# A change to a kernel

A Trainium2 kernel in Tile for eight cores. Each change is traced through the code before it is run; then its result is given, and at the end why.

## The inputs

From the reference program:

~~~python
D_MODEL = 1024
BATCH = 1
SEQ = 512
DEPTH = 2
DIFF_HEADS = 4
DIFF_HD = 64
DIFF_W = DIFF_HEADS * 2 * DIFF_HD
MLA_HEADS = 8
MLA_NOPE = 64
MLA_ROPE = 32
MLA_V = 64
MLA_QK = MLA_NOPE + MLA_ROPE
Q_LORA = 256
KV_LORA = 128
MLA_W = MLA_HEADS * MLA_V
ROPE_THETA = 10000.0
CONV_W = 512
CONV_K = 3
N_BRANCH = 3
PEER_HEADS = 8
N_KEYS = 128
N_EXPERTS = N_KEYS * N_KEYS
PEER_DQ = 256
PEER_DK = PEER_DQ // 2
K_SUB = 16
PEER_TOPK = 16
PEER_CHUNK = 128
PLE_DIM = 256
BLOCK_Q = 128
NORM_EPS = 1e-6
NEG_INF = -1e30
IN_SPLITS = (DIFF_W, DIFF_W, DIFF_W, Q_LORA, KV_LORA, MLA_ROPE, CONV_W, CONV_W, CONV_W, N_BRANCH * D_MODEL)
D_IN = 3 * DIFF_W + Q_LORA + KV_LORA + MLA_ROPE + 3 * CONV_W + N_BRANCH * D_MODEL
kernel_name = "hybrid_diffattn_mla_shortconv_peer"
~~~

The reference program's inputs, by name, type and shape, before any split over the cores:

~~~text
x: bfloat16 [1, 512, 1024]
p: bfloat16 [2, 1, 512, 256]
g_mix: bfloat16 [2, 1024]
w_in: bfloat16 [2, 1024, 6560]
g_diff_q: bfloat16 [2, 64]
g_diff_k: bfloat16 [2, 64]
lam_q1: bfloat16 [2, 64]
lam_k1: bfloat16 [2, 64]
lam_q2: bfloat16 [2, 64]
lam_k2: bfloat16 [2, 64]
g_diff_sub: bfloat16 [2, 128]
g_cq: bfloat16 [2, 256]
w_uq: bfloat16 [2, 256, 768]
g_ckv: bfloat16 [2, 128]
w_ukv: bfloat16 [2, 128, 1024]
g_mla_q: bfloat16 [2, 96]
g_mla_k: bfloat16 [2, 96]
conv_w: bfloat16 [2, 3, 512]
w_br_diff: bfloat16 [2, 512, 1024]
w_br_mla: bfloat16 [2, 512, 1024]
w_br_conv: bfloat16 [2, 512, 1024]
w_out: bfloat16 [2, 1024, 1024]
g_ffn: bfloat16 [2, 1024]
w_query: bfloat16 [2, 1024, 2048]
sub_keys: bfloat16 [2, 2, 8, 128, 128]
u_experts: bfloat16 [2, 16384, 1024]
v_experts: bfloat16 [2, 16384, 1024]
g_ple: bfloat16 [2, 1024]
w_ple_gate: bfloat16 [2, 1024, 1024]
w_ple_proj: bfloat16 [2, 256, 1024]
~~~

## The kernel

This version passes the check below. Parts that the changes do not touch are left out, as marked.

~~~python
import math
import numpy as np
import ml_dtypes
import concourse.bass as bass
from concourse import mybir
F32 = mybir.dt.float32
BF = mybir.dt.bfloat16
FH = mybir.dt.float16
I32 = mybir.dt.int32
AF = mybir.ActivationFunctionType
ALU = mybir.AluOpType
AX = mybir.AxisListType
GRP = [list(range(8))]
CORES = ("core_a", "core_b", "hbm")
NEG = -1e30
CB2 = ("mdiag", "krs", "oblk", "o96", "o128", "iobf")
LNEXP = "natural_log_exp_and_others"
def input_shard_spec():
    m = CORES
    return {
        "x": (None, None, m),
        "g_mix": (None, m), "g_ffn": (None, m), "g_ple": (None, m),
# ... lines 23 to 30 left out
def _bf(a):
    return np.ascontiguousarray(np.asarray(a, np.float32).astype(ml_dtypes.bfloat16))
# ... lines 33 to 37 left out
    bias = np.zeros((8, 128, 768), np.float32)
# ... lines 39 to 90 left out
def kernel(tc, ins, outs):
    nc = tc.nc
    V, S, P, T = nc.vector, nc.scalar, nc.gpsimd, nc.tensor
    TB = _tables()
    dr = {k: nc.inline_tensor(v, name="tb_" + k) for k, v in TB.items()}
    pid = nc.sync.partition_id()
    hid = nc.sync.snap(pid // 2) if False else pid // 2
    MM = T.matmul
    NB = [6, 5, 3]
    UB = 3
# ... lines 101 to 106 left out
    dq = nc.sync
    def ps(shape=(128, 512), dt=F32):
        return pp.tile(list(shape), dt, name="mm", tag="mm")
    def pst(shape=(128, 1024), dt=BF):
        return pt.tile(list(shape), dt, name="tr", tag="tr")
    def cload(key, shape, dt=BF, src=None):
        tl = cp.tile(shape, dt, name="c_" + key)
        dq.dma_start(out=tl[:], in_=src if src is not None else dr[key][:])
        return tl
    cb1 = cload("cb1", [128, 512])
    ident = cb1[:, 0:128]
    sm8 = cb1[0:8, 128:512].rearrange("p (a n) -> p a n", a=3)
    xin = wp.tile([128, 4, 128], BF, name="xin", tag="pin", bufs=1)
    dq.dma_start(out=xin[:], in_=ins["x"][0].rearrange("(a p) d -> p a d", p=128))
    gv = cp.tile([128, 3, 2], BF, name="gv")
    for i, k in enumerate(("g_mix", "g_ffn", "g_ple")):
        dq.dma_start(out=gv[:, i, :], in_=ins[k].rearrange("l p -> p l"), allow_slow_non_contiguous=True)
    gvf = cp.tile([128, 3, 2], F32, name="gvf")
    V.tensor_copy(gvf[:], gv[:])
    ones = cp.tile([128, 128], BF, name="ones")
    V.memset(ones[:], 1.0)
    eps = cp.tile([128, 1], F32, name="eps")
    V.memset(eps[:], 1e-6)
    eps96 = cp.tile([128, 1], F32, name="eps96")
    V.memset(eps96[:], 96e-6)
    tc.keep_in_program_order(S.preload_act_table_set(LNEXP))
    x32 = hp.tile([128, 512], F32, name="x32")
    def load_a(l):
        w = {}
        win = ins["w_in"][l].rearrange("(k p) c -> p k c", p=128)
        wa = wp.tile([128, 8, 256], BF, name="wa")
        wqkv = wp.tile([128, 8, 3, 128], BF, name="wqkv")
        offs = (1536, 2976, 1952, 2464)
        for j in (0, 1):
            dq.dma_start(out=wa[:, :, j * 64:(j + 1) * 64], in_=win[:, :, bass.ds(pid * 64 + offs[j], 64)])
        for j in range(3):
            dq.dma_start(out=wqkv[:, :, j, :], in_=win[:, :, bass.ds(hid * 128 + j * 512, 128)])
        for j in (2, 3):
            dq.dma_start(out=wa[:, :, j * 64:(j + 1) * 64], in_=win[:, :, bass.ds(pid * 64 + offs[j], 64)])
        w["wa"], w["wqkv"] = wa, wqkv
        return w
    def load_b(l, w):
        wu = wp.tile([128, 4, 128], BF, name="wu")
        wkn = wp.tile([128, 2, 128], BF, name="wkn")
        wvv = wp.tile([128, 2, 64], BF, name="wvv")
        P.memset(wkn[:, :, 64:128], 0.0)
        uq = ins["w_uq"][l].rearrange("(r p) m -> p r m", p=64)
        ukv = ins["w_ukv"][l].rearrange("(r p) m -> p r m", p=64)
        for o in (0, 64):
            dq.dma_start(out=wkn[o:o + 64, :, 0:64], in_=ukv[:, :, 0:64])
            dq.dma_start(out=wu[o:o + 64, :, 0:96], in_=uq)
            dq.dma_start(out=wvv[o:o + 64, :, :], in_=ukv[:, :, 64:128])
        P.tensor_copy(wu[:, :, 96:112], wu[:, :, 80:96])
        P.tensor_copy(wu[:, :, 112:128], wu[:, :, 64:80])
        w["wu"], w["wkn"], w["wvv"] = wu, wkn, wvv
        win = ins["w_in"][l].rearrange("(k p) c -> p k c", p=128)
        wg = wp.tile([128, 8, 3, 128], BF, name="wg")
        for b in range(3):
            dq.dma_start(out=wg[:, :, b, :], in_=win[:, :, bass.ds(pid * 128 + 3488 + b * 1024, 128)])
        w["wg"] = wg
    def load_c(l, w):
        wbd = wp.tile([128, 4, 128], BF, name="wbd")
        dq.dma_start(out=wbd[:], in_=ins["w_br_diff"][l].rearrange("(h p) d -> p h d", p=128))
        wbm = wp.tile([128, 4, 128], BF, name="wbm")
        dq.dma_start(out=wbm[:], in_=ins["w_br_mla"][l].rearrange("(p j) d -> p j d", j=4))
        wbc = wp.tile([128, 4, 128], BF, name="wbc")
        dq.dma_start(out=wbc[:], in_=ins["w_br_conv"][l].rearrange("(p j) d -> p j d", j=4))
        w["wbd"], w["wbm"], w["wbc"] = wbd, wbm, wbc
        wo = wp.tile([128, 8, 128], BF, name="wo")
        dq.dma_start(out=wo[:], in_=ins["w_out"][l].rearrange("(k p) d -> p k d", p=128))
        w["wo"] = wo
        wqy = wp.tile([128, 8, 256], BF, name="wqy")
        dq.dma_start(out=wqy[:], in_=ins["w_query"][l].rearrange("(k p) d -> p k d", p=128))
        w["wqy"] = wqy
        sk = wp.tile([128, 2, 128], BF, name="sk")
        dq.dma_start(out=sk[:], in_=ins["sub_keys"][l, :, 0].rearrange("a n d -> n a d"))
        w["sk"] = sk
    def load_ple(l, w):
        wpr = wp.tile([128, 2, 128], BF, name="wpr")
        dq.dma_start(out=wpr[:], in_=ins["w_ple_proj"][l].rearrange("(k p) d -> p k d", p=128))
        pin = wp.tile([128, 4, 256], BF, name="pin", tag="pin", bufs=1)
        dq.dma_start(out=pin[:], in_=ins["p"][l, 0].rearrange("(a p) f -> p a f", p=128))
        wpg = wp.tile([128, 8, 128], BF, name="wpg", tag="wpg", bufs=1)
        dq.dma_start(out=wpg[:], in_=ins["w_ple_gate"][l].rearrange("(k p) d -> p k d", p=128))
        w["wpg"], w["wpr"], w["pin"] = wpg, wpr, pin
    LI = [0.8 - 0.6 * math.exp(-0.3 * l) for l in range(2)]
    def load_gains():
        g8 = cp.tile([128, 2, 8], BF, name="g8")
        P.memset(g8[:].bitcast(F32) if False else g8[:], 0.0)
        gl = lambda k: ins[k].rearrange("l d -> d l").unsqueeze(2)
        for m in range(2):
            for j, k in enumerate(("g_diff_q", "g_diff_k")):
                dq.dma_start(out=g8[64 * m:64 * m + 64, :, j:j + 1], in_=gl(k), allow_slow_non_contiguous=True)
        for j, k in enumerate(("g_mla_q", "g_mla_k")):
            for d0, s0, n in ((0, 0, 96), (96, 80, 16), (112, 64, 16)):
                dq.dma_start(out=g8[d0:d0 + n, :, 2 + j:3 + j], in_=gl(k)[s0:s0 + n], allow_slow_non_contiguous=True)
        dq.dma_start(out=g8[:, :, 4:5], in_=gl("g_diff_sub"), allow_slow_non_contiguous=True)
        for l in range(2):
            dq.dma_start(out=g8[64:128, l, 5:8], in_=ins["conv_w"][l].rearrange("k p -> p k"), allow_slow_non_contiguous=True)
        gf = cp.tile([128, 2, 8], F32, name="gf")
        P.tensor_copy(gf[:], g8[:])
        for l in range(2):
            P.tensor_scalar(gf[:, l, 4:5], gf[:, l, 4:5], 1.0 - LI[l], None, op0=ALU.mult)
        P.tensor_scalar(gf[:, :, 3:4], gf[:, :, 3:4], 96.0 ** 0.5, None, op0=ALU.mult)
        lq = wp.tile([128, 4, 2, 64], BF, name="lq", tag="wpg", bufs=1)
        for i, k in enumerate(("lam_q1", "lam_k1", "lam_q2", "lam_k2")):
            dq.dma_start(out=lq[:, i], in_=ins[k][:].unsqueeze(0).to_broadcast([128, 2, 64]))
        lp = hp.tile([128, 2, 2, 64], F32, name="lp", tag="prj", bufs=1)
        lqv = lq[:].rearrange("p (a b) l f -> p a b l f", a=2)
        for a in range(2):
            P.tensor_tensor(lp[:, a], lqv[:, a, 0], lqv[:, a, 1], op=ALU.mult)
        ls = cp.tile([128, 2, 2], F32, name="ls")
        V.tensor_reduce(ls[:], lp[:], axis=AX.X, op=ALU.add)
        le = cp.tile([128, 2, 2], F32, name="le")
        S.activation(le[:], ls[:], AF.Exp)
        nlam = cp.tile([128, 2], F32, name="nlam")
        P.tensor_tensor(nlam[:], le[:, 1], le[:, 0], op=ALU.subtract)
        for l in range(2):
            P.tensor_scalar(nlam[:, l:l + 1], nlam[:, l:l + 1], -LI[l], None, op0=ALU.add)
        return gf, nlam
    def load_gc():
        gc = cp.tile([64, 2, 8], BF, name="gc")
        P.memset(gc[:], 1.0)
        for l in range(2):
            dq.dma_start(out=gc[:, l, 0:4], in_=ins["g_cq"][l].rearrange("(r p) -> p r", p=64), allow_slow_non_contiguous=True)
            dq.dma_start(out=gc[:, l, 4:6], in_=ins["g_ckv"][l].rearrange("(r p) -> p r", p=64), allow_slow_non_contiguous=True)
        gcs = cp.tile([64, 2, 8], F32, name="gcs")
        P.tensor_tensor(gcs[:], gc[:], sel8.unsqueeze(1).to_broadcast([64, 2, 8]), op=ALU.mult)
        gcc = cp.tile([64, 2], F32, name="gcc")
        V.tensor_reduce(gcc[:], gcs[:], axis=AX.X, op=ALU.add)
        return gcc
    def sumsend(ap, sq, np_, nm):
        p1 = ps()
        MM(p1[0:1, :], lhsT=ones[0:np_, 0:1], rhs=sq[:], start=True, stop=True)
        ss = ap.tile([1, 2, 512], BF, name="ss_" + nm, tag="ss", bufs=1)
        S.activation(ss[:, 0], p1[0:1, :], AF.Copy)
        V.tensor_tensor(ss[:, 1], p1[0:1, :], ss[:, 0], op=ALU.subtract)
        return ss
    def summed(lhs, s8, np_):
        p2 = ps()
        for h in range(2):
            MM(p2[0:np_, :], lhsT=lhs, rhs=s8[:, h, :], start=(h == 0), stop=(h == 1))
        return p2
    def gather_norm(ap, l, which, nm, tr=False, dst=None, mid=None):
        xg = ap.tile([128, 512], FH, name="xg_" + nm, tag="b5", bufs=NB[0])
        V.tensor_scalar(xg[:], x32[:], gvf[:, which, l:l + 1], None, op0=ALU.mult)
        sq = ap.tile([128, 512], BF, name="sq_" + nm, tag="b5", bufs=NB[0])
        S.activation(sq[:], x32[:], AF.Square)
        ss = sumsend(ap, sq, 128, nm)
        XG = dst if dst is not None else hp.tile([128, 8, 512], FH, name="H")
        s8 = ap.tile([8, 2, 512], BF, name="s8_" + nm, tag="s8", bufs=1)
        with tc.collective(replica_groups=GRP, shared_outs=[XG[:], s8[:]], sems=2) as cc:
            i0 = cc.remote_dma_broadcast_einops(XG[:], xg[:], remote_sem=cc.sems[0], repeat="R p t -> S p R t")
            i1 = cc.remote_dma_broadcast_einops(s8[:], ss[:], remote_sem=cc.sems[1], repeat="R p h t -> S (R p) h t")
            cc.wait_inc(cc.sems[0], i0, acquire=[XG[:]])
            cc.wait_inc(cc.sems[1], i1, acquire=[s8[:]])
        if mid is not None:
            mid()
# ... lines 265 to 268 left out
    def rstd(ap, p, np_, nm, cols=512, out=None, e=1e-6):
        ln = ap.tile([128, cols], F32, name="rl_" + nm, tag="f5", bufs=NB[1])
        S.activation(ln[0:np_, :], p, AF.Ln, bias=(eps if e == 1e-6 else eps96)[0:np_, :])
        r = out if out is not None else ap.tile([128, cols], F32, name="rr_" + nm, tag="r5", bufs=NB[2])
        S.activation(r[0:np_, :], ln[0:np_, :], AF.Exp, scale=-0.5)
        return r
    def rstd_t(ap, s8, col, nm):
        pt4 = ps()
        for a in range(4):
            for h in range(2):
                MM(pt4[:, a:a + 1], lhsT=s8[:, h, a * 128:(a + 1) * 128], rhs=col, start=(h == 0), stop=(h == 1))
        rt = ap.tile([128, 4], F32, name="rt_" + nm)
        S.activation(rt[:], pt4[:, 0:4], AF.Ln, bias=eps[:])
        S.activation(rt[:], rt[:], AF.Exp, scale=-0.5)
        return rt
    ust, VEs = {}, {}
    def u_load(l, e):
        if e < 16:
            ust[l, e] = wp.tile([128, 1024], BF, name="ust", bufs=UB)
            dq.dma_start(out=ust[l, e][:], in_=ins["u_experts"][l, e * 128:(e + 1) * 128, :])
    def v_load(l, e):
        if e == 0:
            VEs[l] = cp.tile([128, 16, 1024], BF, name="VE")
        dq.dma_start(out=VEs[l][:, e, :], in_=ins["v_experts"][l, e * 128:(e + 1) * 128, :])
    def ut_tile(l, e):
        ptr = pst((128, 8, 128))
        for k in range(8):
            T.transpose(ptr[:, k, :], ust[l, e][:, k * 128:(k + 1) * 128], ident)
        if e % 2 == 0:
            V.tensor_copy(UT[:, :, e * 128:(e + 1) * 128], ptr[:])
        else:
            S.activation(UT[:, :, e * 128:(e + 1) * 128], ptr[:], AF.Copy)
        u_load(l, e + UB)
# ... lines 302 to 309 left out
    cb2 = cload("cb2", [128, 768])
    mdiag, krs, oblk, o96, o128, iobf = [cb2[:, i * 128:(i + 1) * 128] for i in range(6)]
    bias = cload("cbias", [128, 768], src=dr["cbias"][bass.ds(pid, 1)].rearrange("o p f -> (o p) f"))
    gfa, nlama = load_gains()
    cf = cload("cf", [128, 640], F32)
# ... lines 315 to 318 left out
    TC = 8
    iob = cp.tile([128, 128, TC], BF, name="iob")
    P.tensor_copy(iob[:], iobf.unsqueeze(2).to_broadcast([128, 128, TC]))
    ekey = cp.tile([128, 200], I32, name="ekey")
    P.memset(ekey[:], 0)
    UT = cp.tile([128, 8, 2048], BF, name="UT")
    for e in range(UB):
        u_load(0, e)
    for l in range(2):
        gf, nlam = gfa[:, l, :], nlama[:, l:l + 1]
        with tc.sbuf_pool(name="pa%d" % l, bufs=1, reuse_waits="tile") as ap:
            NB[:] = [6, 5, 3]
            f5 = lambda nm, np_=128, cols=512: ap.tile([np_, cols], F32, name=nm, tag="f5", bufs=NB[1])
            b5 = lambda nm, np_=128, cols=512, dt=BF: ap.tile([np_, cols], dt, name=nm, tag="b5", bufs=NB[0])
            c5 = lambda nm, np_=128, cols=512, dt=FH: ap.tile([np_, cols], dt, name=nm, tag="c5", bufs=3)
            H, r, rT = gather_norm(ap, l, 0, "a", tr=True)
            wa, wqkv = w["wa"], w["wqkv"]
            msa = tc.manual_schedule(engines={mybir.EngineType.DVE, mybir.EngineType.Activation, mybir.EngineType.Pool}); msa.__enter__()
            def proj(lhs):
                p = ps()
                for k in range(8):
                    MM(p[:], lhsT=lhs(k), rhs=H[:, k, :], start=(k == 0), stop=(k == 7))
                return p
# ... lines 342 to 352 left out
            CT = ap.tile([128, 8, 512], FH, name="CT", tag="XG", bufs=1)
            cs8 = ap.tile([8, 2, 512], BF, name="cs8", tag="s8", bufs=1)
            with tc.collective(replica_groups=GRP, shared_outs=[CT[:], cs8[:]], sems=2) as cc:
                i0 = cc.remote_dma_broadcast_einops(CT[:], cT[:], remote_sem=cc.sems[0], repeat="R p t -> S p R t")
                i1 = cc.remote_dma_broadcast_einops(cs8[:], css[:], remote_sem=cc.sems[1], repeat="R p h t -> S (R p) h t")
                cc.wait_inc(cc.sems[0], i0, acquire=[CT[:]])
                cc.wait_inc(cc.sems[1], i1, acquire=[cs8[:]])
            cx = ap.tile([128, 512], F32, name="cx")
            V.tensor_tensor(cx[64:128, :], pA[64:128, :], r[64:128, :], op=ALU.mult)
# ... lines 362 to 366 left out
            t1 = ap.tile([128, 2, 128], F32, name="t1", tag="f5", bufs=NB[1])
            V.tensor_scalar(t1[:], pqv[:, :, 0, :], sel[:, 0:1], None, op0=ALU.mult)
            qs = ap.tile([128, 2, 128], F32, name="qs", tag="f5", bufs=NB[1])
# ... lines 370 to 384 left out
            pB = proj(lambda k: wa[:, k, 128:256])
            pn2 = ps()
            MM(pn2[:], lhsT=oblk, rhs=ksq[:], start=True, stop=True)
            vd = ap.tile([128, 4, 128], FH, name="vd")
# ... lines 389 to 392 left out
            u = ap.tile([128, 514], F32, name="u")
            P.memset(u[64:128, 0:2], 0.0)
            V.tensor_tensor(u[64:128, 2:514], pB[64:128, :], cx[64:128, :], op=ALU.mult)
            kn = ap.tile([128, 512], FH, name="kn")
            V.scalar_tensor_tensor(kn[:], kr_[:], gf[:, 1:2], rk[:], op0=ALU.mult, op1=ALU.mult)
            cbs = f5("cbs")
            V.tensor_tensor(cbs[64:128, :], pB[0:64, :], r[0:64, :], op=ALU.mult)
            RK = ap.tile([128, 512], F32, name="RK")
# ... lines 401 to 409 left out
            zzq = b5("zzq")
            S.activation(zzq[:], pmq[:], AF.Square)
            qg = f5("qg")
            V.scalar_tensor_tensor(qg[:], pmq[:], gf[:, 2:3], cs, op0=ALU.mult, op1=ALU.mult)
            zk = f5("zk")
            V.tensor_tensor(zk[:], pmk[:], RK[:], op=ALU.mult)
            zzk = b5("zzk")
            S.activation(zzk[:], zk[:], AF.Square)
            sc = 0.125
            nm = ap.tile([128, 4], F32, name="nm")
            zs = ap.tile([128, 4], F32, name="zs")
            nms = ap.tile([128, 4], F32, name="nms")
            el = ap.tile([128, 2, 256], FH, name="el")
            eh = ap.tile([128, 2, 512], FH, name="eh")
            dsc = {}
            def dscore(m):
                r0, r1 = 64 * m, 64 * m + 64
                p = ps()
                MM(p[:, 0:256], lhsT=ident, rhs=bias[:, 0:256], start=True, stop=False)
                MM(p[:, 0:256], lhsT=qn[r0:r1, 0:128], rhs=kn[r0:r1, 0:256], start=False, stop=True)
                ph = ps()
                MM(ph[:], lhsT=ident, rhs=bias[:, 256:768], start=True, stop=False)
                MM(ph[:], lhsT=qn[r0:r1, 128:256], rhs=kn[r0:r1, :], start=False, stop=True)
                dsc[m] = (p, ph)
            def dmax(m):
                p, ph = dsc[m]
                V.tensor_reduce(nm[:, m:m + 1], p[:, 0:256], axis=AX.X, op=ALU.max, negate=True)
                V.tensor_scalar(nms[:, m:m + 1], nm[:, m:m + 1], sc, None, op0=ALU.mult)
                V.tensor_reduce(nm[:, 2 + m:3 + m], ph[:], axis=AX.X, op=ALU.max, negate=True)
                V.tensor_scalar(nms[:, 2 + m:3 + m], nm[:, 2 + m:3 + m], sc, None, op0=ALU.mult)
            def dexp(m):
                p, ph = dsc[m]
                S.activation(el[:, m, :], p[:, 0:256], AF.Exp, bias=nms[:, m:m + 1], scale=sc, accum_out=zs[:, m:m + 1])
                S.activation(eh[:, m, :], ph[:], AF.Exp, bias=nms[:, 2 + m:3 + m], scale=sc, accum_out=zs[:, 2 + m:3 + m])
            dscore(0)
            pz = ps()
            MM(pz[0:96, :], lhsT=o96[:, 0:96], rhs=zzk[:], start=True, stop=True)
            rrk = rstd(ap, pz[0:96, :], 96, "mk", e=96e-6)
            kg = f5("kg")
            V.scalar_tensor_tensor(kg[:], zk[:], gf[:, 3:4], cs, op0=ALU.mult, op1=ALU.mult)
            V.tensor_tensor(kg[64:96, :], kg[64:96, :], kg[96:128, :], op=ALU.add)
            V.tensor_tensor(qg[64:96, :], qg[64:96, :], qg[96:128, :], op=ALU.add)
            rcT = rstd_t(ap, cs8, sm8[:, 1, 0:1], "cq")
            rvT = rstd_t(ap, cs8, sm8[:, 2, 0:1], "cv")
# ... lines 454 to 458 left out
            kh = ap.tile([96, 2, 512], FH, name="kh")
            qh = ap.tile([96, 2, 512], FH, name="qh")
            S.activation(qh[:, 0, :], qg[0:96, :], AF.Copy)
            P.tensor_tensor(qh[:, 1, :], qg[0:96, :], qh[:, 0, :], op=ALU.subtract)
            S.activation(kh[:, 0, :], kq[:], AF.Copy)
            dmax(0)
            V.tensor_tensor(kh[:, 1, :], kq[:], kh[:, 0, :], op=ALU.subtract)
            dexp(0)
            dscore(1)
            fq = ap.tile([128, 4], F32, name="fq")
# ... lines 469 to 479 left out
            cw = gf[:, 5:8]
            ys = [f5("y%d" % i) for i in range(3)]
            ut_tile(l, 0)
            mnm = ap.tile([128, 4], F32, name="mnm")
            mzs = ap.tile([128, 4], F32, name="mzs")
            mn2 = ap.tile([128, 4], F32, name="mn2")
            em = ap.tile([128, 4, 512], FH, name="em", tag="E4", bufs=1)
            mrz = ap.tile([128, 4], F32, name="mrz")
            mdg = ap.tile([128, 4, 128], FH, name="mdg")
            mp = {}
            def mscore(b):
                pm = mp[b] = ps()
                n = 128 * (b + 1)
                for x, y in ((0, 0), (1, 0), (0, 1)):
                    MM(pm[:, 0:n], lhsT=qh[:, x, b * 128:(b + 1) * 128], rhs=kh[:, y, 0:n], start=(x + y == 0), stop=False)
                MM(pm[:, n - 128:n], lhsT=ident, rhs=mdiag, start=False, stop=True)
            def mexp(b):
                pm, n = mp[b], 128 * (b + 1)
                V.tensor_reduce(mnm[:, b:b + 1], pm[:, 0:n], axis=AX.X, op=ALU.max, negate=True)
                V.tensor_tensor(mn2[:, b:b + 1], mnm[:, b:b + 1], fq[:, b:b + 1], op=ALU.mult)
                S.activation(em[:, b, 0:n], pm[:, 0:n], AF.Exp, bias=mn2[:, b:b + 1], scale=fq[:, b:b + 1], accum_out=mzs[:, b:b + 1])
            def mdiagz(b):
                V.reciprocal(mrz[:, b:b + 1], mzs[:, b:b + 1])
                V.tensor_scalar(mdg[:, b, :], ident, mrz[:, b:b + 1], None, op0=ALU.mult)
# ... lines 504 to 509 left out
            rz = ap.tile([128, 4], F32, name="rz")
# ... lines 511 to 513 left out
            dg = ap.tile([128, 4, 128], FH, name="dg")
# ... lines 515 to 526 left out
            vm = ap.tile([128, 4, 64], FH, name="vm")
# ... lines 528 to 535 left out
            mt = ap.tile([128, 10, 128], FH, name="mt")
# ... lines 537 to 539 left out
            at = ap.tile([128, 6, 128], FH, name="at")
            V.tensor_copy(at[:, 0:2, :], pa[:, 0:2, :])
            V.tensor_copy(at[:, 2:6, :], pb[:])
            ut_tile(l, 1)
# ... lines 544 to 548 left out
            YM = ap.tile([128, 4, 512], FH, name="YM", tag="E4", bufs=1)
            with tc.collective(replica_groups=GRP, shared_outs=[YM[:]], sems=1) as cc:
                i2 = cc.remote_dma_broadcast_einops(YM[:], ym[:], remote_sem=cc.sems[0], repeat="R (i j) t -> S (R i) j t", sizes={"j": 4})
                cc.wait_inc(cc.sems[0], i2, acquire=[YM[:]])
            po = ps()
            for kb in range(2):
# ... lines 555 to 557 left out
            osq = b5("osq", cols=256)
            S.activation(osq[:], po[:, 0:256], AF.Square)
            for i in range(3):
                S.activation(ys[i][64:128, :], u[64:128, i:i + 512], AF.Copy, scale=cw[64:128, i:i + 1])
            P.tensor_tensor(ys[0][64:128, :], ys[0][64:128, :], ys[1][64:128, :], op=ALU.add)
            P.tensor_tensor(ys[0][64:128, :], ys[0][64:128, :], ys[2][64:128, :], op=ALU.add)
            yc = ap.tile([128, 512], FH, name="yc")
            P.tensor_tensor(yc[64:128, :], ys[0][64:128, :], cbs[64:128, :], op=ALU.mult)
            ut_tile(l, 2)
# ... lines 567 to 571 left out
            YD = ap.tile([128, 2, 8, 128], FH, name="YD")
            YC = ap.tile([128, 4, 512], FH, name="YC")
            with tc.collective(replica_groups=GRP, shared_outs=[YD[:], YC[:]], sems=2) as cc:
                i0 = cc.remote_dma_broadcast_einops(YD[:], yd[:].rearrange("p (b t) -> p b t", b=2), remote_sem=cc.sems[0], repeat="R p b t -> S p b R t")
                i1 = cc.remote_dma_broadcast_einops(YC[:], yc[64:128, :], remote_sem=cc.sems[1], repeat="R (i j) t -> S (R i) j t", sizes={"j": 4})
                cc.wait_inc(cc.sems[0], i0, acquire=[YD[:]])
                cc.wait_inc(cc.sems[1], i1, acquire=[YC[:]])
            gs = ap.tile([128, 3, 512], FH, name="gs")
            for b in range(3):
                pg = proj(lambda k: w["wg"][:, k, b, :])
                ge = f5("ge")
                V.tensor_tensor(ge[:], pg[:], r[:], op=ALU.mult)
                V.tensor_scalar(ge[:], ge[:], -80.0, None, op0=ALU.max)
                S.activation(ge[:], ge[:], AF.Exp, scale=-1.0)
                S.activation(ge[:], ge[:], AF.Ln, bias=1.0)
                S.activation(gs[:, b, :], ge[:], AF.Exp, scale=-1.0)
            YDv = YD[:].rearrange("p b (h s) t -> p h b s t", s=2)
            m0, m1, m2 = f5("m0"), f5("m1"), f5("m2")
            pbm = ps()
            for j in range(4):
                MM(pbm[:], lhsT=w["wbm"][:, j, :], rhs=YM[:, j, :], start=(j == 0), stop=(j == 3))
            V.tensor_tensor(m1[:], gs[:, 1, :], pbm[:], op=ALU.mult)
            pbd = ps()
            for h in range(4):
# ... lines 596 to 604 left out
            MX = ap.tile([128, 8, 512], FH, name="MX", tag="XG", bufs=1)
            with tc.collective(replica_groups=GRP, shared_outs=[MX[:]], sems=1) as cc:
                i0 = cc.remote_dma_broadcast_einops(MX[:], mx[:], remote_sem=cc.sems[0], repeat="R p t -> S p R t")
                cc.wait_inc(cc.sems[0], i0, acquire=[MX[:]])
            for e in range(3, 10):
                ut_tile(l, e)
# ... lines 611 to 616 left out
        skT = wp.tile([128, 2, 128], BF, name="skT")
        prj = hp.tile([128, 512], BF, name="prj", tag="prj", bufs=1)
        def fill_b():
# ... lines 620 to 623 left out
            for e in range(10, 16):
                ut_tile(l, e)
                if e == 11:
                    ptr = pst((128, 8, 128))
                    for a in range(4):
                        for f in range(2):
                            T.transpose(ptr[:, f * 4 + a, :], w["pin"][:, a, f * 128:(f + 1) * 128], ident)
                    pTt = ap.tile([128, 2, 512], BF, name="pTt", tag="q2", bufs=1)
                    S.activation(pTt[:].rearrange("p f t -> p (f t)"), ptr[:].rearrange("p a t -> p (a t)"), AF.Copy)
                    ppj = ps()
                    for f in range(2):
                        MM(ppj[:], lhsT=w["wpr"][:, f, :], rhs=pTt[:, f, :], start=(f == 0), stop=(f == 1))
                    S.activation(prj[:], ppj[:], AF.Copy)
        load_ple(l, w)
        with tc.sbuf_pool(name="pb%d" % l, bufs=1, reuse_waits="tile") as ap:
            NB[:] = [2, 1, 1]
            XB, r = gather_norm(ap, l, 1, "b", mid=fill_b, dst=ap.tile([128, 8, 512], FH, name="XB", tag="snd", bufs=2))
            H = hp.tile([128, 8, 512], FH, name="H")
            for e in range(16):
                v_load(l, e)
            qT = ap.tile([128, 2, 512], FH, name="qT", tag="q2", bufs=1)
            r16 = ap.tile([128, 512], FH, name="r16")
            S.activation(r16[:], r[:], AF.Copy)
            for k in range(8):
                V.tensor_tensor(H[:, k, :], XB[:, k, :], r16[:], op=ALU.mult)
            AT = ap.tile([128, 2, 16, 8, 32], FH, name="AT")
            def u_tile(e):
                pu = ps()
                for k in range(8):
                    MM(pu[:], lhsT=UT[:, k, e * 128:(e + 1) * 128], rhs=H[:, k, :], start=(k == 0), stop=(k == 7))
                S.activation(AT[:, :, e].rearrange("p h r t -> p r h t"), pu[:].rearrange("p (r h t) -> p r h t", r=8, h=2), AF.Gelu)
# ... lines 655 to 659 left out
            se = ap.tile([128, 4, 2, 128], I32, name="se", tag="e4", bufs=1)
# ... lines 661 to 667 left out
            for e in range(7):
                u_tile(e)
            sef = se[:].bitcast(F32)
            TT = ap.tile([128, 2, 2, 4, 16], F32, name="TT")
            for tt in range(4):
                for a in range(2):
                    o = TT[:, a, 0, tt, :]
                    V.max(o[:, 0:8], sef[:, tt, a, :])
                    s2 = ap.tile([128, 128], F32, name="s2", bufs=2)
                    V.match_replace(s2[:], o[:, 0:8], sef[:, tt, a, :], -3e38)
                    V.max(o[:, 8:16], s2[:])
            ids = ap.tile([128, 2, 64], I32, name="ids")
# ... lines 680 to 683 left out
            cand = ap.tile([128, 2, 4, 50], F32, name="cand")
# ... lines 685 to 696 left out
            bst = ap.tile([128, 4, 16], F32, name="bst")
            for tt in range(4):
                V.max(bst[:, tt, 0:8], cand[:, 0, tt, :])
                s3 = ap.tile([128, 50], F32, name="s3", bufs=2)
                V.match_replace(s3[:], bst[:, tt, 0:8], cand[:, 0, tt, :], -3e38)
                V.max(bst[:, tt, 8:16], s3[:])
            msk = ap.tile([128, 4, 50], F32, name="msk")
            V.tensor_tensor(msk[:], cand[:, 0], bst[:, :, 15:16].to_broadcast([128, 4, 50]), op=ALU.is_ge)
            dlt = ap.tile([128, 4, 50], F32, name="dlt")
# ... lines 706 to 708 left out
            idi = ap.tile([128, 200], I32, name="idi")
            V.tensor_scalar(idi[:], cand[:, 1].rearrange("p t n -> p (t n)"), 65536.0, None, op0=ALU.mult)
            V.tensor_tensor(idi[:], idi[:], ekey[:], op=ALU.bitwise_or)
            key = ap.tile([128, 4, 50], F32, name="key")
            V.tensor_tensor(key[:].rearrange("p t n -> p (t n)"), idi[:].bitcast(F32), msk[:].rearrange("p t n -> p (t n)"), op=ALU.mult)
            kv = ap.tile([128, 4, 16], F32, name="kv")
            for tt in range(4):
                V.max(kv[:, tt, 0:8], key[:, tt, :])
                s3 = ap.tile([128, 50], F32, name="s3", bufs=2)
# ... lines 718 to 720 left out
            ix = ap.tile([128, 2, 64], I32, name="ix")
            V.tensor_scalar(ix[:, 0, :], kvf.bitcast(I32), 23, None, op0=ALU.logical_shift_right)
            V.tensor_scalar(ix[:, 1, :], kvf.bitcast(I32), 16, 127, op0=ALU.logical_shift_right, op1=ALU.bitwise_and)
            sp = ap.tile([128, 4, 3, 16], BF, name="sp")
# ... lines 725 to 727 left out
            zg = ap.tile([128, 4], F32, name="zg")
            V.tensor_reduce(zg[:], gvw, axis=AX.X, op=ALU.add)
            rg = ap.tile([128, 4], F32, name="rg")
# ... lines 731 to 735 left out
            sps = ap.tile([48, 8, 64], BF, name="sps")
            V.tensor_copy(sps[:].rearrange("p s t -> p (s t)"), ptr[0:48, 0:512])
            spr = ap.tile([128, 3, 64], BF, name="spr")
            with tc.collective(replica_groups=GRP, shared_outs=[spr[:]], sems=1) as cc:
                i0 = cc.remote_dma_broadcast_einops(spr[:], sps[:], remote_sem=cc.sems[0], rearrange="R (c k) S t -> S (R k) c t", sizes={"c": 3})
                cc.wait_inc(cc.sems[0], i0, acquire=[spr[:]])
            for e in range(7, 8):
                u_tile(e)
            Gr = ap.tile([128, 2, 8, 16, 32], FH, name="Gr")
            for hf in range(2):
                Gs = ap.tile([128, 8, 16, 32], FH, name="Gs", tag="snd", bufs=2)
                Gv = Gs[:].rearrange("p s i t -> p t (s i)")
                for c2 in range(32 // TC):
                    t0 = hf * 32 + c2 * TC
                    o2 = ap.tile([128, 128, TC], BF, name="o2", bufs=2)
                    o1 = ap.tile([128, 128, TC], BF, name="o1", bufs=2)
# ... lines 752 to 761 left out
                    u_tile(8 + hf * (32 // TC) + c2)
                with tc.collective(replica_groups=GRP, shared_outs=[Gr[:, hf]], sems=1) as cc:
                    i0 = cc.remote_dma_broadcast_einops(Gr[:, hf].rearrange("p r i t -> p r (i t)"), Gs[:].rearrange("p s i t -> p s (i t)"),
                                                        remote_sem=cc.sems[0], rearrange="R p S f -> S p R f")
                    cc.wait_inc(cc.sems[0], i0, acquire=[Gr[:, hf]])
            tc.keep_in_program_order(S.preload_act_table_set(LNEXP))
            if l == 0:
                wn = load_a(1)
                load_b(1, wn)
                load_c(1, wn)
                for e in range(UB):
                    u_load(1, e)
            def v_half(hf, lo, hi, Os):
                for dt in range(lo, hi):
                    pvv = ps()
                    for e in range(16):
                        MM(pvv[:, 0:256], lhsT=VEs[l][:, e, dt * 128:(dt + 1) * 128], rhs=AT[:, hf, e].rearrange("p r t -> p (r t)"), start=(e == 0), stop=(e == 15))
                    if dt % 2 == 0:
                        V.tensor_copy(Os[:, dt, :], pvv[:, 0:256])
                    else:
                        S.activation(Os[:, dt, :], pvv[:, 0:256], AF.Copy)
            def v_send(hf, Os):
                Or = ap.tile([128, 8, 256], FH, name="Or", tag="e4", bufs=1)
                with tc.collective(replica_groups=GRP, shared_outs=[Or[:]], sems=1) as cc:
                    i0 = cc.remote_dma_broadcast_einops(Or[:], Os[:], remote_sem=cc.sems[0], rearrange="R p S f -> S p R f")
                    cc.wait_inc(cc.sems[0], i0, acquire=[Or[:]])
                return Or
            def v_add(hf, Or):
                prs = ps()
                for r_ in range(8):
                    MM(prs[:, 0:256], lhsT=ident, rhs=Or[:, r_, :], start=(r_ == 0), stop=(r_ == 7))
                xv = x32[:].rearrange("p (r h t) -> p h r t", r=8, h=2)[:, hf]
                V.tensor_tensor(xv, xv, prs[:, 0:256].rearrange("p (r t) -> p r t", r=8), op=ALU.add)
# ... lines 795 to 797 left out
            Os0 = ap.tile([128, 8, 256], FH, name="Os", tag="snd", bufs=2)
            v_half(0, 0, 8, Os0)
            Or0 = v_send(0, Os0)
            Os1 = ap.tile([128, 8, 256], FH, name="Os", tag="snd", bufs=2)
# ... lines 802 to 805 left out
        with tc.sbuf_pool(name="pc%d" % l, bufs=1, reuse_waits="tile") as ap:
# ... lines 807 to 811 left out
            ge = ap.tile([128, 512], F32, name="gep", tag="f5", bufs=NB[1])
# ... lines 813 to 821 left out
            else:
                xo = ap.tile([128, 512], BF, name="xo")
# ... lines 824 to 827 left out
                xt = ap.tile([128, 4, 128], BF, name="xt")
                V.tensor_copy(xt[:].rearrange("p a d -> p (a d)"), ptr[:, 0:512])
                XO = ap.tile([128, 4, 1024], BF, name="XO")
                with tc.collective(replica_groups=GRP, shared_outs=[XO[:]], sems=1) as cc:
                    i0 = cc.remote_dma_broadcast_einops(XO[:], xt[:], remote_sem=cc.sems[0], repeat="R p a d -> S p a (R d)")
                    cc.wait_inc(cc.sems[0], i0, acquire=[XO[:]])
                ov = outs[0][0].rearrange("(a p) d -> p a d", p=128)
                for a in range(4):
# ... lines 836 to 840 left out
~~~

## The check

Each version is built for the chip and then run in the instruction-level simulator with its race detector on. The run must end, and the outputs must be finite and agree with the reference within bounds. A version can fail by a data race, a semaphore race, a deadlock, NaN or inf, wrong values, a read of memory that it has not written, or a refusal by the build. The simulator fills memory that was never written with NaN and refuses most reads of bytes that still belong to an earlier tile. Tile gives a tile its slot at its first write; tiles of one tag take their slots in the order in which the code first writes them, while other ready work may be reordered; a deadlock over slots is found when the kernel is built. The race detector takes semaphore waits and drains, with what follows from them, as order. Queue order serves between TensorE's matmuls and transposes, except in the row-tile case below; on another engine it does not order a compute instruction's write after an earlier compute instruction's read, whatever the distance. It also counts as data races, when nothing orders them, two engines on one PSUM bank and 32-partition quadrant, reads included; two matmuls from different row tiles of one tiling mode into one bank and quadrant; and two Pool instructions in which different Q7 cores both read or both write the same 16 partitions, the cores being counted from each operand's start partition. A wait on an engine's compute instruction covers its earlier compute instructions. Most reads of SBUF or PSUM bytes last written under another tensor's name are refused, padding included.

## Change 1, to the kernel above

~~~diff
--- before.py
+++ after.py
@@ -97,7 +97,7 @@
     hid = nc.sync.snap(pid // 2) if False else pid // 2
     MM = T.matmul
     NB = [6, 5, 3]
-    UB = 3
+    UB = 5
     ms_cm = tc.manual_schedule(engines={mybir.EngineType.PE, mybir.EngineType.SP}); ms_cm.__enter__()
     cp_cm = tc.sbuf_pool(name="cp", bufs=1); cp = cp_cm.__enter__()
     wp_cm = tc.sbuf_pool(name="wp", bufs=1); wp = wp_cm.__enter__()
@@ -139,11 +139,13 @@
         offs = (1536, 2976, 1952, 2464)
         for j in (0, 1):
             dq.dma_start(out=wa[:, :, j * 64:(j + 1) * 64], in_=win[:, :, bass.ds(pid * 64 + offs[j], 64)])
-        for j in range(3):
-            dq.dma_start(out=wqkv[:, :, j, :], in_=win[:, :, bass.ds(hid * 128 + j * 512, 128)])
-        for j in (2, 3):
-            dq.dma_start(out=wa[:, :, j * 64:(j + 1) * 64], in_=win[:, :, bass.ds(pid * 64 + offs[j], 64)])
         w["wa"], w["wqkv"] = wa, wqkv
+        def rest():
+            for j in range(3):
+                dq.dma_start(out=wqkv[:, :, j, :], in_=win[:, :, bass.ds(hid * 128 + j * 512, 128)])
+            for j in (2, 3):
+                dq.dma_start(out=wa[:, :, j * 64:(j + 1) * 64], in_=win[:, :, bass.ds(pid * 64 + offs[j], 64)])
+        w["rest"] = rest
         return w
     def load_b(l, w):
         wu = wp.tile([128, 4, 128], BF, name="wu")
@@ -307,16 +309,17 @@
     csel = cload("csel", [128, 10], F32, src=dr["csel"][bass.ds(pid, 1)].rearrange("o p f -> (o p) f"))
     sel, sel8 = csel[:, 0:2], csel[0:64, 2:10]
     gcc = load_gc()
+    gfa, nlama = load_gains()
     cb2 = cload("cb2", [128, 768])
     mdiag, krs, oblk, o96, o128, iobf = [cb2[:, i * 128:(i + 1) * 128] for i in range(6)]
     bias = cload("cbias", [128, 768], src=dr["cbias"][bass.ds(pid, 1)].rearrange("o p f -> (o p) f"))
-    gfa, nlama = load_gains()
+    w["rest"]()
     cf = cload("cf", [128, 640], F32)
     cs = cf[:, 0:512]
     iota7 = cf[:, 512:640].bitcast(I32)
     load_b(0, w)
     load_c(0, w)
-    TC = 8
+    TC = 4
     iob = cp.tile([128, 128, TC], BF, name="iob")
     P.tensor_copy(iob[:], iobf.unsqueeze(2).to_broadcast([128, 128, TC]))
     ekey = cp.tile([128, 200], I32, name="ekey")
@@ -327,7 +330,7 @@
     for l in range(2):
         gf, nlam = gfa[:, l, :], nlama[:, l:l + 1]
         with tc.sbuf_pool(name="pa%d" % l, bufs=1, reuse_waits="tile") as ap:
-            NB[:] = [6, 5, 3]
+            NB[:] = [6, 8, 3]
             f5 = lambda nm, np_=128, cols=512: ap.tile([np_, cols], F32, name=nm, tag="f5", bufs=NB[1])
             b5 = lambda nm, np_=128, cols=512, dt=BF: ap.tile([np_, cols], dt, name=nm, tag="b5", bufs=NB[0])
             c5 = lambda nm, np_=128, cols=512, dt=FH: ap.tile([np_, cols], dt, name=nm, tag="c5", bufs=3)
@@ -382,7 +385,6 @@
             ksq = b5("ksq")
             S.activation(ksq[:], kr_[:], AF.Square)
             rq = rstd(ap, pn[:, 0:256], 128, "q", 256)
-            pB = proj(lambda k: wa[:, k, 128:256])
             pn2 = ps()
             MM(pn2[:], lhsT=oblk, rhs=ksq[:], start=True, stop=True)
             vd = ap.tile([128, 4, 128], FH, name="vd")
@@ -390,13 +392,8 @@
             qn = c5("qn", cols=256)
             V.scalar_tensor_tensor(qn[:], qsf, gf[:, 0:1], rq[:], op0=ALU.mult, op1=ALU.mult)
             rk = rstd(ap, pn2[:], 128, "k")
-            u = ap.tile([128, 514], F32, name="u")
-            P.memset(u[64:128, 0:2], 0.0)
-            V.tensor_tensor(u[64:128, 2:514], pB[64:128, :], cx[64:128, :], op=ALU.mult)
             kn = ap.tile([128, 512], FH, name="kn")
             V.scalar_tensor_tensor(kn[:], kr_[:], gf[:, 1:2], rk[:], op0=ALU.mult, op1=ALU.mult)
-            cbs = f5("cbs")
-            V.tensor_tensor(cbs[64:128, :], pB[0:64, :], r[0:64, :], op=ALU.mult)
             RK = ap.tile([128, 512], F32, name="RK")
             P.memset(RK[64:128, :], 1.0)
             pmk = ps()
@@ -407,14 +404,15 @@
             pmq = ps()
             for c in range(4):
                 MM(pmq[:], lhsT=w["wu"][:, c, :], rhs=CT[:, c, :], start=(c == 0), stop=(c == 3))
+            zk = f5("zk")
+            V.tensor_tensor(zk[:], pmk[:], RK[:], op=ALU.mult)
+            zzk = b5("zzk")
+            S.activation(zzk[:], zk[:], AF.Square)
             zzq = b5("zzq")
             S.activation(zzq[:], pmq[:], AF.Square)
             qg = f5("qg")
             V.scalar_tensor_tensor(qg[:], pmq[:], gf[:, 2:3], cs, op0=ALU.mult, op1=ALU.mult)
-            zk = f5("zk")
-            V.tensor_tensor(zk[:], pmk[:], RK[:], op=ALU.mult)
-            zzk = b5("zzk")
-            S.activation(zzk[:], zk[:], AF.Square)
+            pB = proj(lambda k: wa[:, k, 128:256])
             sc = 0.125
             nm = ap.tile([128, 4], F32, name="nm")
             zs = ap.tile([128, 4], F32, name="zs")
@@ -442,6 +440,14 @@
                 S.activation(el[:, m, :], p[:, 0:256], AF.Exp, bias=nms[:, m:m + 1], scale=sc, accum_out=zs[:, m:m + 1])
                 S.activation(eh[:, m, :], ph[:], AF.Exp, bias=nms[:, 2 + m:3 + m], scale=sc, accum_out=zs[:, 2 + m:3 + m])
             dscore(0)
+            ut_tile(l, 0)
+            u = ap.tile([128, 514], F32, name="u")
+            P.memset(u[64:128, 0:2], 0.0)
+            V.tensor_tensor(u[64:128, 2:514], pB[64:128, :], cx[64:128, :], op=ALU.mult)
+            cw = gf[:, 5:8]
+            ys = [f5("y%d" % i) for i in range(3)]
+            for i in range(3):
+                S.activation(ys[i][64:128, :], u[64:128, i:i + 512], AF.Copy, scale=cw[64:128, i:i + 1])
             pz = ps()
             MM(pz[0:96, :], lhsT=o96[:, 0:96], rhs=zzk[:], start=True, stop=True)
             rrk = rstd(ap, pz[0:96, :], 96, "mk", e=96e-6)
@@ -449,6 +455,8 @@
             V.scalar_tensor_tensor(kg[:], zk[:], gf[:, 3:4], cs, op0=ALU.mult, op1=ALU.mult)
             V.tensor_tensor(kg[64:96, :], kg[64:96, :], kg[96:128, :], op=ALU.add)
             V.tensor_tensor(qg[64:96, :], qg[64:96, :], qg[96:128, :], op=ALU.add)
+            cbs = f5("cbs")
+            V.tensor_tensor(cbs[64:128, :], pB[0:64, :], r[0:64, :], op=ALU.mult)
             rcT = rstd_t(ap, cs8, sm8[:, 1, 0:1], "cq")
             rvT = rstd_t(ap, cs8, sm8[:, 2, 0:1], "cv")
             pzq = ps()
@@ -461,8 +469,16 @@
             S.activation(qh[:, 0, :], qg[0:96, :], AF.Copy)
             P.tensor_tensor(qh[:, 1, :], qg[0:96, :], qh[:, 0, :], op=ALU.subtract)
             S.activation(kh[:, 0, :], kq[:], AF.Copy)
+            V.tensor_tensor(kh[:, 1, :], kq[:], kh[:, 0, :], op=ALU.subtract)
             dmax(0)
-            V.tensor_tensor(kh[:, 1, :], kq[:], kh[:, 0, :], op=ALU.subtract)
+            P.tensor_tensor(ys[0][64:128, :], ys[0][64:128, :], ys[1][64:128, :], op=ALU.add)
+            P.tensor_tensor(ys[0][64:128, :], ys[0][64:128, :], ys[2][64:128, :], op=ALU.add)
+            yc = ap.tile([128, 512], FH, name="yc")
+            P.tensor_tensor(yc[64:128, :], ys[0][64:128, :], cbs[64:128, :], op=ALU.mult)
+            YC = ap.tile([128, 4, 512], FH, name="YC")
+            with tc.collective(replica_groups=GRP, shared_outs=[YC[:]], sems=1) as cc:
+                i1 = cc.remote_dma_broadcast_einops(YC[:], yc[64:128, :], remote_sem=cc.sems[0], repeat="R (i j) t -> S (R i) j t", sizes={"j": 4})
+                cc.wait_inc(cc.sems[0], i1, acquire=[YC[:]])
             dexp(0)
             dscore(1)
             fq = ap.tile([128, 4], F32, name="fq")
@@ -477,9 +493,6 @@
             for a in range(4):
                 for c in range(2):
                     MM(pmv[:, a, :], lhsT=CT[:, 4 + c, a * 128:(a + 1) * 128], rhs=w["wvv"][:, c, :], start=(c == 0), stop=(c == 1))
-            cw = gf[:, 5:8]
-            ys = [f5("y%d" % i) for i in range(3)]
-            ut_tile(l, 0)
             mnm = ap.tile([128, 4], F32, name="mnm")
             mzs = ap.tile([128, 4], F32, name="mzs")
             mn2 = ap.tile([128, 4], F32, name="mn2")
@@ -507,6 +520,8 @@
             mexp(2)
             mscore(1)
             mscore(0)
+            ut_tile(l, 1)
+            ut_tile(l, 2)
             rz = ap.tile([128, 4], F32, name="rz")
             V.reciprocal(rz[:], zs[:])
             V.tensor_scalar(rz[:, 1:2], rz[:, 1:2], nlam, None, op0=ALU.mult)
@@ -540,7 +555,6 @@
             at = ap.tile([128, 6, 128], FH, name="at")
             V.tensor_copy(at[:, 0:2, :], pa[:, 0:2, :])
             V.tensor_copy(at[:, 2:6, :], pb[:])
-            ut_tile(l, 1)
             pmo = ps()
             for n_, (kb, o, nb) in enumerate(((0, 0, 4), (1, 4, 3), (2, 7, 2), (3, 9, 1))):
                 MM(pmo[0:64, kb * 128:512], lhsT=vm[:, kb, :], rhs=mt[:, o:o + nb, :], start=(n_ == 0), stop=(n_ == 3))
@@ -550,6 +564,18 @@
             with tc.collective(replica_groups=GRP, shared_outs=[YM[:]], sems=1) as cc:
                 i2 = cc.remote_dma_broadcast_einops(YM[:], ym[:], remote_sem=cc.sems[0], repeat="R (i j) t -> S (R i) j t", sizes={"j": 4})
                 cc.wait_inc(cc.sems[0], i2, acquire=[YM[:]])
+            gs = ap.tile([128, 3, 512], FH, name="gs")
+            ge = [f5("ge%d" % i) for i in range(3)]
+            def gate_a(b):
+                pg = proj(lambda k: w["wg"][:, k, b, :])
+                V.tensor_tensor(ge[b][:], pg[:], r[:], op=ALU.mult)
+                V.tensor_scalar(ge[b][:], ge[b][:], -80.0, None, op0=ALU.max)
+            def gate_b(b):
+                S.activation(ge[b][:], ge[b][:], AF.Exp, scale=-1.0)
+                S.activation(ge[b][:], ge[b][:], AF.Ln, bias=1.0)
+                S.activation(gs[:, b, :], ge[b][:], AF.Exp, scale=-1.0)
+            gate_a(1)
+            gate_b(1)
             po = ps()
             for kb in range(2):
                 MM(po[:, 0:128], lhsT=vd[:, kb, :], rhs=at[:, kb, :], start=(kb == 0), stop=(kb == 1))
@@ -557,40 +583,29 @@
                 MM(po[:, 128:256], lhsT=vd[:, kb, :], rhs=at[:, 2 + kb, :], start=(kb == 0), stop=(kb == 3))
             osq = b5("osq", cols=256)
             S.activation(osq[:], po[:, 0:256], AF.Square)
-            for i in range(3):
-                S.activation(ys[i][64:128, :], u[64:128, i:i + 512], AF.Copy, scale=cw[64:128, i:i + 1])
-            P.tensor_tensor(ys[0][64:128, :], ys[0][64:128, :], ys[1][64:128, :], op=ALU.add)
-            P.tensor_tensor(ys[0][64:128, :], ys[0][64:128, :], ys[2][64:128, :], op=ALU.add)
-            yc = ap.tile([128, 512], FH, name="yc")
-            P.tensor_tensor(yc[64:128, :], ys[0][64:128, :], cbs[64:128, :], op=ALU.mult)
-            ut_tile(l, 2)
+            gate_a(0)
             pon = ps()
             MM(pon[:, 0:256], lhsT=o128, rhs=osq[:], start=True, stop=True)
             ro = rstd(ap, pon[:, 0:256], 128, "o", 256)
             yd = c5("yd", cols=256)
             V.scalar_tensor_tensor(yd[:], po[:, 0:256], gf[:, 4:5], ro[:], op0=ALU.mult, op1=ALU.mult)
             YD = ap.tile([128, 2, 8, 128], FH, name="YD")
-            YC = ap.tile([128, 4, 512], FH, name="YC")
-            with tc.collective(replica_groups=GRP, shared_outs=[YD[:], YC[:]], sems=2) as cc:
+            with tc.collective(replica_groups=GRP, shared_outs=[YD[:]], sems=1) as cc:
                 i0 = cc.remote_dma_broadcast_einops(YD[:], yd[:].rearrange("p (b t) -> p b t", b=2), remote_sem=cc.sems[0], repeat="R p b t -> S p b R t")
-                i1 = cc.remote_dma_broadcast_einops(YC[:], yc[64:128, :], remote_sem=cc.sems[1], repeat="R (i j) t -> S (R i) j t", sizes={"j": 4})
                 cc.wait_inc(cc.sems[0], i0, acquire=[YD[:]])
-                cc.wait_inc(cc.sems[1], i1, acquire=[YC[:]])
-            gs = ap.tile([128, 3, 512], FH, name="gs")
-            for b in range(3):
-                pg = proj(lambda k: w["wg"][:, k, b, :])
-                ge = f5("ge")
-                V.tensor_tensor(ge[:], pg[:], r[:], op=ALU.mult)
-                V.tensor_scalar(ge[:], ge[:], -80.0, None, op0=ALU.max)
-                S.activation(ge[:], ge[:], AF.Exp, scale=-1.0)
-                S.activation(ge[:], ge[:], AF.Ln, bias=1.0)
-                S.activation(gs[:, b, :], ge[:], AF.Exp, scale=-1.0)
+            gate_b(0)
+            gate_a(2)
+            gate_b(2)
+            for e in range(3, 6):
+                ut_tile(l, e)
             YDv = YD[:].rearrange("p b (h s) t -> p h b s t", s=2)
             m0, m1, m2 = f5("m0"), f5("m1"), f5("m2")
             pbm = ps()
             for j in range(4):
                 MM(pbm[:], lhsT=w["wbm"][:, j, :], rhs=YM[:, j, :], start=(j == 0), stop=(j == 3))
             V.tensor_tensor(m1[:], gs[:, 1, :], pbm[:], op=ALU.mult)
+            for e in range(6, 8):
+                ut_tile(l, e)
             pbd = ps()
             for h in range(4):
                 MM(pbd[:], lhsT=w["wbd"][:, h, :], rhs=YDv[:, h], start=(h == 0), stop=(h == 3))
@@ -606,7 +621,7 @@
             with tc.collective(replica_groups=GRP, shared_outs=[MX[:]], sems=1) as cc:
                 i0 = cc.remote_dma_broadcast_einops(MX[:], mx[:], remote_sem=cc.sems[0], repeat="R p t -> S p R t")
                 cc.wait_inc(cc.sems[0], i0, acquire=[MX[:]])
-            for e in range(3, 10):
+            for e in range(8, 16):
                 ut_tile(l, e)
             pw = ps()
             for k in range(8):
@@ -621,19 +636,16 @@
             for a in range(2):
                 T.transpose(ptr[:, a, :], w["sk"][:, a, :], ident)
             V.tensor_copy(skT[:], ptr[:, 0:2, :])
-            for e in range(10, 16):
-                ut_tile(l, e)
-                if e == 11:
-                    ptr = pst((128, 8, 128))
-                    for a in range(4):
-                        for f in range(2):
-                            T.transpose(ptr[:, f * 4 + a, :], w["pin"][:, a, f * 128:(f + 1) * 128], ident)
-                    pTt = ap.tile([128, 2, 512], BF, name="pTt", tag="q2", bufs=1)
-                    S.activation(pTt[:].rearrange("p f t -> p (f t)"), ptr[:].rearrange("p a t -> p (a t)"), AF.Copy)
-                    ppj = ps()
-                    for f in range(2):
-                        MM(ppj[:], lhsT=w["wpr"][:, f, :], rhs=pTt[:, f, :], start=(f == 0), stop=(f == 1))
-                    S.activation(prj[:], ppj[:], AF.Copy)
+            ptr = pst((128, 8, 128))
+            for a in range(4):
+                for f in range(2):
+                    T.transpose(ptr[:, f * 4 + a, :], w["pin"][:, a, f * 128:(f + 1) * 128], ident)
+            pTt = ap.tile([128, 2, 512], BF, name="pTt", tag="q2", bufs=1)
+            S.activation(pTt[:].rearrange("p f t -> p (f t)"), ptr[:].rearrange("p a t -> p (a t)"), AF.Copy)
+            ppj = ps()
+            for f in range(2):
+                MM(ppj[:], lhsT=w["wpr"][:, f, :], rhs=pTt[:, f, :], start=(f == 0), stop=(f == 1))
+            S.activation(prj[:], ppj[:], AF.Copy)
         load_ple(l, w)
         with tc.sbuf_pool(name="pb%d" % l, bufs=1, reuse_waits="tile") as ap:
             NB[:] = [2, 1, 1]
@@ -645,7 +657,7 @@
             r16 = ap.tile([128, 512], FH, name="r16")
             S.activation(r16[:], r[:], AF.Copy)
             for k in range(8):
-                V.tensor_tensor(H[:, k, :], XB[:, k, :], r16[:], op=ALU.mult)
+                (P if k in (4, 7) else V).tensor_tensor(H[:, k, :], XB[:, k, :], r16[:], op=ALU.mult)
             AT = ap.tile([128, 2, 16, 8, 32], FH, name="AT")
             def u_tile(e):
                 pu = ps()
@@ -665,7 +677,7 @@
                     MM(pss[:, q, :], lhsT=qT[:, a, tt * 128:(tt + 1) * 128], rhs=skT[:, a, :], start=True, stop=True)
                 V.scalar_tensor_tensor(se[:, 2 * t2:2 * t2 + 2].rearrange("p a b n -> p (a b) n"), pss[:].bitcast(I32), -128,
                                        iota7[:].unsqueeze(1).to_broadcast([128, 4, 128]), op0=ALU.bitwise_and, op1=ALU.bitwise_or)
-            for e in range(7):
+            for e in range(8):
                 u_tile(e)
             sef = se[:].bitcast(F32)
             TT = ap.tile([128, 2, 2, 4, 16], F32, name="TT")
@@ -739,8 +751,9 @@
             with tc.collective(replica_groups=GRP, shared_outs=[spr[:]], sems=1) as cc:
                 i0 = cc.remote_dma_broadcast_einops(spr[:], sps[:], remote_sem=cc.sems[0], rearrange="R (c k) S t -> S (R k) c t", sizes={"c": 3})
                 cc.wait_inc(cc.sems[0], i0, acquire=[spr[:]])
-            for e in range(7, 8):
+            for e in range(8, 10):
                 u_tile(e)
+            un = [10]
             Gr = ap.tile([128, 2, 8, 16, 32], FH, name="Gr")
             for hf in range(2):
                 Gs = ap.tile([128, 8, 16, 32], FH, name="Gs", tag="snd", bufs=2)
@@ -759,7 +772,9 @@
                             MM(pg[:, t, :], lhsT=o2[:, :, g4 * 4 + t], rhs=o1[:, :, g4 * 4 + t], start=True, stop=True)
                         tq = c2 * TC + g4 * 4
                         S.activation(Gv[:, tq:tq + 4, :], pg[:], AF.Copy)
-                    u_tile(8 + hf * (32 // TC) + c2)
+                    if c2 % 2 == 1 and un[0] < 16:
+                        u_tile(un[0])
+                        un[0] += 1
                 with tc.collective(replica_groups=GRP, shared_outs=[Gr[:, hf]], sems=1) as cc:
                     i0 = cc.remote_dma_broadcast_einops(Gr[:, hf].rearrange("p r i t -> p r (i t)"), Gs[:].rearrange("p s i t -> p s (i t)"),
                                                         remote_sem=cc.sems[0], rearrange="R p S f -> S p R f")
@@ -767,6 +782,7 @@
             tc.keep_in_program_order(S.preload_act_table_set(LNEXP))
             if l == 0:
                 wn = load_a(1)
+                wn["rest"]()
                 load_b(1, wn)
                 load_c(1, wn)
                 for e in range(UB):
~~~

### Trace

1. Hunks in order.
   - UB 3→5: `ust` slots.
   - `load_a`: the wqkv DMAs and the second half of wa move into `rest()`.
   - `load_gains` moves ahead of cb2, `rest()` is called after cbias, and TC goes 8→4.
   - NB[1] 5→8: tag f5.
   - pB moves below pmq; u and cbs move down; zk moves ahead of zzq.
   - `ut_tile(l, 0)`, u and the three ys activations follow `dscore(0)`; cbs comes after the qg add.
   - The kh[1]/dmax order swaps. The Pool adds, yc and a YC collective move up behind the qh subtract.
   - ut tiles 1–15 are redistributed. The gates split into `gate_a`/`gate_b` with three ge tiles; YD gets its own collective.
   - `fill_b` loses its ut tiles. H k=4 and 7 go to Pool. `u_tile` calls are renumbered. `rest()` is called for layer 1.

2. Does ust with five slots stay consistent? The prefill loads e=0..4. `ut_tile(l,0)` loads 5 into slot 0 after its transposes, `ut_tile(l,10)` loads 15, and e=11..15 load nothing because of `if e < 16`. Tiles are consumed as 0, 1, 2, 3–5, 6–7, 8–15: sixteen, each once. Layer 1's prefill comes in pb0, after all sixteen reads in pa0. Consistent.

3. Does every `u_tile` still run once? 0–7, then 8–9, then `un` from 10. With TC=4, c2 runs 0..7, and odd c2 fires four times per half: 10–13 for hf=0, then 14, 15 and a stop at `un[0] < 16`. All sixteen AT columns are written before `v_half`. In the body, tq = c2*4 + g4*4; the g4 range is left out, so it is not judged.

4. Are wqkv and wa written before use? `w["rest"]()` precedes the layer loop, and `wn["rest"]()` follows `load_a(1)`. Both write under the same tile names, and the reads are in pa. `load_gains` uses its own tiles, LI and `ins`, none produced by cb2. Closed by those lines.

5. Space in pa, in printed bytes per partition.
   - cp: UT and VE 65536; cb1 1024, ones 256, cb2 1536, cbias 1536, cf 2560, iob 1024, ekey 800; small tiles about 512. Sum 74784.
   - wp: wa 4096, wqkv 6144, wu/wkn/wvv 1792, wg 6144, three branch weights 3072, wo 2048, wqy 4096, sk/wpr/skT 1536, pin 2048, wpg 2048, ust 10240. Sum 43264.
   - hp: x32, H, prj = 11264.
   - pa: b5 6144, ss and s8 4096, f5 16384, r5 6144, XG 8192, c5 3072, E4 4096, YD and YC 8192, gs 3072, and the rest printed about 23456. Sum about 82848.
   - Total about 212160 against about 208 KiB. It fits by under 1 KiB. Tiles in left-out lines (kr_, kq and others) may use existing tags or their own, so the total cannot be completed.

6. Can f5 with eight slots deadlock? Writes run zk, qg, y0, y1, y2, rl_mk, kg, cbs: eight live tiles at most. zk frees at kg, and rl_mk at rrk. The next f5 tile can take one of those. Later ge1, ge0, rl_o, ge2 and m0–m2 make seven, and y0–y2 and cbs have ended at yc. No cycle in the printed lines.

7. PSUM tag mm: pB is held until cbs. In between PE opens p, ph and pz. cbs needs only pB and r, behind kg, whose rrk is not an operand. p and ph of m=0 end at `dexp(0)`, ahead of `dscore(1)`. With pmk and pmq freed by zk and qg, four banks are live here. The pp count is left out, but no wait points forward.

8. Is the YC split ordered? yc[64:128] is written by Pool before the broadcast, the layout (8 × 16 partitions, j=4) is unchanged, and `cc.wait_inc(cc.sems[0], i1, acquire=[YC[:]])` gives it its own wait. Every core issues YC, then YM, then YD. Closed.

9. New Pool neighbours. The qh subtract is `P.tensor_tensor(qh[:, 1, :], qg[0:96, :], qh[:, 0, :]...)`. After it come S kh[0], V kh[1] and V dmax, then `P.tensor_tensor(ys[0][64:128, :], ys[0][64:128, :], ys[1][64:128, :]...)`. The printed lines are contiguous, so nothing on Pool stands between. The check counts cores from each operand's start partition. The subtract starts at 0, so cores 4 and 5 serve partitions 64–79 and 80–95. The add starts at 64, so cores 0 and 1 serve those same partitions. Both instructions read them and both write them.

10. Does a wait order the two? The add needs ys[0] and ys[1] from ScalarE. Those activations stand before rrk, well ahead of S's `qh[:, 0, :]` copy, which the subtract already waited for. So the add's inputs are covered with no further wait, and in any case a wait on those activations says nothing about the subtract. The two share no tile, so no dependency arises between them. f5 slot reuse does not help: the ys slots were claimed by S earlier. The Trainium skill's GPSIMD page says consecutive Pool instructions are not a barrier between Q7 cores: a core begins N+1 once its share of N is done.

11. Was the order there before? The removed block had the ys activations after `osq`, which waits on po. po depends on at, the softmax chain and, in PE order, the mla score matmuls that read qh, hence on the subtract. The add's wait on S therefore covered the subtract. The move removes that chain. The second add's wait on the first comes too late for the first.

12. Other Pool pairs. u's memset at 64 is followed by the subtract, ordered by u → S ys → S qh[0] → subtract. RK's memset reaches it through zk on V. H k=4 and 7 are [128, …] fp16 SBUF operands starting at 0, legal for Pool, on disjoint columns of H.

13. Gates: ge[b] is written by V, then S in place, and gs[:, b] is read by the m's afterwards; r is still live. `fill_b`'s pin transposes come after load_ple, and q2 passes from pTt to qT. These close by the tile dependencies.

14. Ranking: the Pool pair in step 9 has no order on any schedule, since Pool follows program order inside the manual schedule. It is met in the first layer. A lack of space is possible but cannot be shown from the printed lines. The forecast is a data race between the qh subtract and the first ys add.

Verdict before the run: it fails with a data race (chance of passing: 27 in 100).

### Result

The version passed the check.

## Why change 1 passed

A near version deadlocked:

~~~text
concourse.bass_interp.DeadlockException: Deadlock detected!
Tile mm_500 (needed by I-501, InstMatmult from kernel.py::464) is waiting for a slot of tag 'mm' (without tag= or offset=, a tile's tag is its name) of pool 'pp' (bufs=6); all of that tag's slots are held by mm_423, mm_437, mm_440, mm_464, mm_476, mm_488.
Tile ust_597 (needed by I-598, InstDMACopy from kernel.py::290) is waiting for a slot of tag 'ust' (without tag= or offset=, a tile's tag is its name) of pool 'wp' (bufs=5); all of that tag's slots are held by ust_235, ust_237, ust_239, ust_241, ust_453.
[cut]
~~~

From that version to this one:

~~~diff
--- before.py
+++ after.py
@@ -331,5 +331,5 @@
         gf, nlam = gfa[:, l, :], nlama[:, l:l + 1]
         with tc.sbuf_pool(name="pa%d" % l, bufs=1, reuse_waits="tile") as ap:
-            NB[:] = [6, 5, 3]
+            NB[:] = [6, 8, 3]
             f5 = lambda nm, np_=128, cols=512: ap.tile([np_, cols], F32, name=nm, tag="f5", bufs=NB[1])
             b5 = lambda nm, np_=128, cols=512, dt=BF: ap.tile([np_, cols], dt, name=nm, tag="b5", bufs=NB[0])
~~~

Tag `f5` could most easily have broken. The change moves `ys = [f5("y%d" % i) for i in range(3)]` ahead of `rrk`, while `zk` and `qg` are live. That makes five tiles. `rstd` then needs a sixth, `rl_mk`, from the same tag.

None of the five frees first:
- `zk` waits for `kg`, which is the tag's next tile after `rl_mk`.
- `qg` waits for the `qh` copy and the `qh` subtract.
- `y0` to `y2` wait for the Pool adds and the `yc` multiply, which stand behind the `qh` subtract, behind ScalarE's `qh` copy, behind the `rl_mk` Ln itself.

The manual schedule keeps that order on DVE, Activation and Pool. `NB[:] = [6, 8, 3]` gives the Ln its slot. Eight covers `zk`, `qg`, `y0` to `y2`, `rl_mk`, `kg` and `cbs` together.

The near version differs only in the 5. The part of its message shown names `mm` and `ust`, not `f5`; they are likely downstream. The six `mm` slots are likely `pB`, `p`, `ph`, `pz` and the two `pt4`, all awaiting ScalarE or DVE, so `mm_500` (likely `pzq`) waits. PE never reaches `ut_tile(l, 1)`, so `ust_597` waits too. Tile releases a slot only after every access to its tile; the message shows the tiles that wait for such a release. The build stops there, so nothing reaches a chip.

The trace in hindsight. Step 10 failed, and the verdict with it; steps 9 and 11 stand. Step 10 said of the `qh` subtract and the first `ys` add, "The two share no tile, so no dependency arises between them". It assumed that Tile adds no wait for two Pool instructions whose Q7 cores differ. No printed line states that, and the Tile notes say that it generates all semaphores. The run, with its race detector on, reported nothing. Whether a wait was added or another order exists is not shown. The core count itself (cores 4 and 5 against 0 and 1) stands, and the hazard is real on trn2 if the pair is unordered. Step 14's "no order on any schedule" was therefore too strong.

Step 6 visited the right tag and its eight-tile count is correct. It did not test the old value 5, where `y0` to `y2` close a cycle through `rl_mk`, which the printed order shows. Step 7 listed four banks but left out the two `pt4`. With them, six are held where the near version stops. Step 14's possible second fault, space, is absent: the version built.

To carry over. When tiles of a shared tag are written earlier under a manual schedule, count those live at the next write of that tag and follow each holder's last reader back through engine order to the waiting instruction. An unordered Pool pair should not be called certain unless something printed shows that Tile adds no wait.
